# A change to a kernel

A Trainium2 kernel in raw Bass. Each change is traced through the code before it is run; then its result is given, and at the end why.

## The inputs

From the reference program:

~~~python
D_MODEL = 1024
BATCH = 1
SEQ = 256
DEPTH = 2
HEAD_DIM = 64
N_Q_HEADS = 8
N_KV_HEADS = 2
GQA_GROUP = N_Q_HEADS // N_KV_HEADS
ATTN_WIDTH = N_Q_HEADS * HEAD_DIM
KV_WIDTH = N_KV_HEADS * HEAD_DIM
N_CONV_GROUPS = 8
CONV_WIDTH = N_CONV_GROUPS * HEAD_DIM
MIX_WIDTH = ATTN_WIDTH + CONV_WIDTH
CONV_K = 3
WINDOW = 128
BLOCK = 128
D_FF = 2816
NORM_EPS = 1e-6
Q_END = ATTN_WIDTH
K_END = Q_END + KV_WIDTH
V_END = K_END + KV_WIDTH
CB_END = V_END + CONV_WIDTH
CC_END = CB_END + CONV_WIDTH
CH_END = CC_END + CONV_WIDTH
IN_WIDTH = CH_END
DEPTH_2 = 1
N_META = 16
GRID_W = 64
EPS = 1e-6
MLA_HEADS = 8
MLA_NOPE = 128
MLA_ROPE = 64
MLA_V = 128
MLA_Q_RANK = 256
MLA_KV_RANK = 256
MLA_WIDTH = MLA_HEADS * MLA_V
ROPE_BASE = 10000.0
Q_BLOCK = 128
NA_HEADS = 16
NA_HEAD_DIM = 64
NA_WIDTH = NA_HEADS * NA_HEAD_DIM
NA_WIN_R = 8
NA_WIN_C = 16
D_INNER = MLA_WIDTH + NA_WIDTH
IN_SIZES = (MLA_Q_RANK, MLA_KV_RANK, MLA_ROPE, MLA_WIDTH, NA_WIDTH, NA_WIDTH, NA_WIDTH, NA_WIDTH)
def setup_inputs(seed=0):
    out = dict(first_inputs(seed))
    for name, value in second_inputs(seed + 1).items():
        if name != "x":
            out[name + "_2"] = value
    return out
def setup_inputs(seed=0):
    import zlib
    import numpy as np
    out = dict(_drawn_inputs(seed))
    spreads = {}
    factors = {'attn_sink': 4.513,
     'norm_w_2': 6.012,
     'q_lat_norm_w_2': 8.0,
     'kv_lat_norm_w_2': 8.0,
     'mla_qn_w_2': 8.0,
     'mla_qpe_w_2': 8.0,
     'mla_kn_w_2': 8.0,
     'mla_kpe_w_2': 8.0,
     'na_q_norm_w_2': 8.0,
     'na_k_norm_w_2': 8.0,
     'na_meta_bias_2': 3.65}
    for name, (base, spread) in spreads.items():
        noise = np.random.default_rng([zlib.crc32(name.encode()), seed]).standard_normal(out[name].shape)
        drawn = base * np.exp(spread * noise) if base else spread * noise
        out[name] = jnp.asarray(drawn.astype(out[name].dtype))
    for name, factor in factors.items():
        out[name] = (out[name] * factor).astype(out[name].dtype)
    return out
~~~

## The kernel

This version passes the check below. Parts that the changes do not touch are left out, as marked.

~~~python
from contextlib import ExitStack
import numpy as np
import concourse.bass as bass
from concourse import mybir
F32 = mybir.dt.float32
F32R = mybir.dt.float32r
ACT = mybir.ActivationFunctionType
ALU = mybir.AluOpType
AX_X = mybir.AxisListType.X
P = 128
D = 1024
KT = D // P
T = 256
META = 16
TM = T + META
# ... lines 16 to 20 left out
HEADS, HD, BLK = 8, 64, 128
QT = HEADS * HD // P
CT = 4
MH, MN, MR = 8, 128, 64
NH = 16
GW, WR, WC = 64, 4, 16
QC, KC = 32, 40
HS = TM + 48
KW = KC * WR
NW = META + KW
NK = META + T + META
EDGE = META + 16 * WR
RELR, RELC = 15, 31
SLOTS = 4
PRIME = 1
LEAD = SLOTS - 1
PT8 = 8 * P
ASIDE = {('gu1', 1): 48, ('gu1', 2): 8, ('gu2', 1): 48, ('gu2', 2): 40, ('qkv', 1): 16}
HALF = FT // 2
PTD = HALF * P
# ... lines 41 to 46 left out
        self.pieces, self.start, self.before, self.w8, self.cols = pieces, start, before, w8, cols
# ... lines 48 to 52 left out
    phases, before, w8 = {}, [0] * SLOTS, 0
# ... lines 54 to 58 left out
        before = [b + u for b, u in zip(before, slot_uses(pieces, start))]
# ... lines 60 to 70 left out
def mla_outputs():
    outs, piece = [], 0
    for kinds in ([("kv", 0)], [("kv", 1)], [("kpe", 0)], [("ql", 0)], [("ql", 1)], [("gate", 0)],
                  [("uv", t) for t in range(3)], [("kn", h) for h in range(4)], [("gate", 1)],
                  [("kn", h) for h in range(4, 8)], [("gate", 2)], [("uv", 3 + t) for t in range(3)],
                  [("qn", h) for h in range(4)], [("gate", 3)], [("qn", h) for h in range(4, 8)], [("gate", 4)],
                  [("qpe", j) for j in range(MH // 2)], [("gate", 5)], [("gate", 6)], [("gate", 7)]):
# ... lines 78 to 82 left out
    outs = [("naq", j, base + j) for j in range(8)]
# ... lines 84 to 93 left out
NORM_WIDTH = {"kv": 256, "kpe": 64, "ql": 256, "kn": 128, "qn": 128, "qpe": 64, "naq": 64, "nak": 64}
TOKENS = {"kv": TM, "kpe": TM, "ql": T, "kn": TM, "qn": T, "qpe": T, "naq": T, "nak": TM, "gate": T}
# ... lines 96 to 99 left out
HEAD_GAIN = {"kv": 0, "ql": 2, "kn": 4, "qn": 5, "kpe": 6, "qpe": 7, "naq": 8, "nak": 9}
SMALL = G_HEAD + 10
def build(nc, xT, metaT, w8, wd, small, mats, btab, rope, colmask, metabias, relbias, out):
    with ExitStack() as ctx:
        def sem(name):
# ... lines 105 to 110 stand in the diff
        wlo = sb("w_lo", [P, SLOTS, PTD], F32R)
        sb("h_hi_phase", [P, 48])
        hhi = sb("h_hi", [P, KT * HS], F32R)
        hlo = sb("h_lo", [P, KT * HS], F32R)
        sq = sb("squares", [P, 2, TM])
        h32 = sb("h_32", [P, 4, TM])
        sg = sb("silu_gate", [P, 2, T])
        g32 = sb("gated_32", [P, 2, T])
        lnv = sb("ln_mean", [P, 2, TM])
        acc = lnv[:, 1]
        rs = sb("rstd", [P, 2, TM])
        s_all = sb("scores_sb", [P, 4 * TM])
        pr_all = sb("probs", [P, 4 * TM])
        PT = sb("probs_T", [P, 4, 3 * BLK])
        S, Pr = (a[:, 0:6 * BLK].rearrange("p (s c) -> p s c", s=2) for a in (s_all, pr_all))
# ... lines 126 to 131 left out
        rop = sb("rope_sb", [P, 2, TM])
# ... lines 133 to 142 left out
        ident, ones64, rot = mat[:, 0, :], mat[:, 1, :], mat[:, 2, :]
        with ExitStack() as first:
# ... lines 145 to 158 left out
        with ExitStack() as second:
            sb("y_hi_phase", [P, 48], F32, second)
            yhi = sb("y_hi", [P, 16 * T], F32R, second)
            ylo = sb("y_lo", [P, 16 * T], F32R, second)
            k_all = sb("k_heads", [P, 8 * NK], F32, second)
            kn = k_all[:, 0:8 * TM].rearrange("p (h c) -> p h c", h=8)
            kna = k_all[:].rearrange("p (h c) -> p h c", h=8)
            qn = sb("q_heads", [P, 8, T], F32, second)
            qp = sb("q_rope", [P, MH // 2, T], F32, second)
            V = sb("v_heads", [P, 3, D], F32, second)
            kp = sb("k_rope", [P, TM], F32, second)
# ... lines 170 to 181 stand in the diff
        bank = [ctx.enter_context(nc.psum_tensor(f"bank{i}", [P, 512], F32)) for i in range(8)]
        SCORE, SCORES, TRANS, OUT, SUM, XSUM = 4, (4, 5), (6, 7), 1, 7, 6
        raw_full = [sem(f"raw_full{s}") for s in range(SLOTS)]
        hi_ready = [sem(f"hi_ready{s}") for s in range(SLOTS)]
        lo_ready = [sem(f"lo_ready{s}") for s in range(SLOTS)]
# ... lines 187 to 208 left out
        sc_done, nm_done, sink_set = sem("sc_done"), sem("nm_done"), sem("sink_set")
        exp_done, den_done, rec_done = sem("exp_done"), sem("den_done"), sem("rec_done")
        tr_done, pt_done, pv_done = sem("tr_done"), sem("pt_done"), sem("pv_done")
        pn_done = sem("pn_done")
        fx_done = sem("fx_done")
        fin_set, wsq_step, w6_set = sem("fin_set"), sem("wsq_step"), sem("w6_set")
        wsum_done, xsum_done = sem("wsum_done"), sem("xsum_done")
# ... lines 216 to 221 stand in the diff
        nav_copied, nav_turned = sem("nav_copied"), sem("nav_turned")
        silu_all = sem("silu_all_done")
        th_done = sem("th_done")
        fill_taken = sem("fill_taken")
# ... lines 226 to 235 left out
        def unit(v0, step, hh):
            return v0 + 2 * step + hh
        U0 = LAYERS * HEADS
        STEPS0 = LAYERS * QT
        NA0 = U0 + 2 * MH
# ... lines 241 to 251 left out
        def score_bank(step, hh, mla):
            at = step % 2 * NW
            return bank[2 * (step % 2) + hh][:, 0:TM] if mla else bank[hh][:, at:at + NW]
        def key_window(b):
            return slice(0, NW) if b == 0 else slice(NK - NW, NK)
        def probs_window(v):
            at = 0 if v % 4 < 2 else NK - NW - EDGE
# ... lines 259 to 265 left out
        def _(sp):
# ... lines 267 to 271 left out
            def load(src, cols, slot, count):
                sp.wait_ge(lo_ready[slot], count - 1)
                sp.dma_start(raw[:, slot, 0:cols], src).then_inc(raw_full[slot], 16)
            def load_phase(name, l, ffn=None):
                ph = PHASES[name]
                def piece(i, j):
                    src = w8[l * W8_LAYER + (ph.w8 + i) + j * SLOTS] if ffn is None else \
# ... lines 279 to 306 left out
            def load_bias(step):
                p, b, s0 = step // 2, step % 2, 2 * (step % 2)
                if step >= 2:
                    sp.wait_ge(rel_ready, 2 * (step - 1))
                for r in range(WR):
                    t, c = r // 2, r % 2 * GW + QC * b
                    src = relbias[2 * p:2 * p + 2, c:c + QC, 2 - 2 * t:6 - 2 * t, :].rearrange("h c r k -> c h (r k)")
                    sp.dma_start(raw[r::WR, s0:s0 + 2, PT8:PT8 + T], src).then_inc(rel_loaded[b], 16)
# ... lines 315 to 319 left out
            for piece in range(FILL0, SECOND):
                load2(piece)
                step = piece - FILL0 - LEAD
# ... lines 323 to 329 left out
        def _(pool):
# ... lines 331 to 342 left out
            def add_squares(q, weighted=False):
                for k in range(KT - 1):
                    pool.wait_ge(sq_done[k % 2], q * 4 + k // 2 + 1)
                    if weighted:
                        dst = wsq if k else wacc
                        if k:
                            pool.wait_ge(wsq_step, 2 * k - 1)
                        pool.tensor_scalar(dst, sq[:, k % 2, 0:T], w6[:, k:k + 1], None, ALU.mult).then_inc(wsq_step, 1)
# ... lines 351 to 359 left out
            def final_gains():
                pool.tensor_tensor(g67, sml[:, 6 * KT:7 * KT], sml[:, 7 * KT:8 * KT], ALU.mult)
                pool.tensor_tensor(w6, sml[:, 6 * KT:7 * KT], sml[:, 6 * KT:7 * KT], ALU.mult).then_inc(fin_set, 1)
# ... lines 363 to 365 left out
            def meta_squares():
                pool.wait_ge(c_loaded, C_LOADS)
                pool.tensor_tensor(msq, xm, xm, ALU.mult).then_inc(msq_step, 1)
# ... lines 369 to 371 left out
            def meta_normed():
# ... lines 373 to 376 left out
                pool.tensor_tensor(hm, hm, sml[:, 7 * KT:8 * KT].unsqueeze(2).broadcast_to([P, KT, META]), ALU.mult)\
# ... lines 378 to 380 left out
            pool.dma_start(rop[:], rope).then_inc(c_loaded, 16)
# ... lines 382 to 385 left out
            pool.dma_start(x[:, :, T:TM], metaT).then_inc(c_loaded, 16)
# ... lines 387 to 389 left out
            for l in range(LAYERS):
# ... lines 391 to 393 left out
                for jj in range(CT):
# ... lines 395 to 400 left out
                    for n, at in enumerate((yj, yb[:], yc[:])):
                        pool.tensor_scalar(at, u[:, 2 - n:T + 2 - n], tap[2 - n], None, ALU.mult).then_inc(y_step, 1)
# ... lines 403 to 406 left out
                    pool.wait_ge(y_step, c * 6 + (5 + PRIME))
                    pool.tensor_tensor(yj, yj, rs[:, 0, 0:T], ALU.mult).then_inc(y_step, 1)
                if l == 0:
                    meta_normed()
                add_squares(3 * l + 2)
# ... lines 412 to 417 stand in the diff
            pool.memset(Prn[:, 0:2, NW:EDGE + P], 0.0)
            pool.memset(Prn[:, 2:4, 0:NK - NW - EDGE], 0.0)
            for step in range(NH):
                p, b, s0 = step // 2, step % 2, 2 * (step % 2)
                two = slice(s0, s0 + 2)
                if step >= 2:
                    pool.wait_ge(nm_done, U0 + 2 * MH + 2 * (step - 1))
                at_meta, at = (0, META) if b == 0 else (KW, 0)
                pool.tensor_copy(rel[:, two, at_meta:at_meta + META], metab[:, 2 * p:2 * p + 2, :])
                pool.wait_ge(rel_loaded[b], 64 * (step // 2 + 1))
# ... lines 428 to 435 left out
        def _(act):
# ... lines 437 to 439 left out
            def split(slot, cols, count, at=0):
                act.wait_ge(raw_full[slot], count * 16)
                act.wait_ge(w_used[slot], count - 1)
                act.activation(whi[:, slot, at:at + cols], raw[:, slot, 0:cols], ACT.Copy).then_inc(hi_ready[slot], 1)
# ... lines 444 to 450 left out
            def square(p, src):
                act.activation(sq[:, p, 0:src.shape[-1]], src, ACT.Square).then_inc(sq_done[p], 1)
# ... lines 453 to 456 left out
            def final_norm():
                act.wait_ge(hm_step, 2)
                act.activation(hm_hi, hm, ACT.Copy).then_inc(hm_hi_done, 1)
# ... lines 460 to 471 left out
            def high(q, k, slot):
                act.wait_ge(h32_done, (q - 1) * KT + k + 1)
                act.activation(hhi[:, bass.ds(k * HS, T)], h32[:, slot, 0:T], ACT.Copy).then_inc(h_hi, 1)
# ... lines 475 to 477 left out
            def gate_up(name, nxt, l, w, ahead):
                n11 = l * (2 * HALF) + w * HALF
                act.preload_act_table(ACT.Silu)
                def lap(j, last, done=0):
                    for r in range(SLOTS):
# ... lines 483 to 490 left out
                        else:
                            act.wait_ge(g_mul[p], count + PRIME)
                            f = j * 2 + p if not last else FT - 2 + p
                            act.activation(ghi[:, f, :], g32[:, p], ACT.Copy).then_inc(g_hi[p], 1)
# ... lines 495 to 531 left out
            def pt_first(l, p):
                for hh in range(2):
                    u = 2 * p + hh
                    act.wait_ge(tr_done, l * HEADS + u + 1)
                    act.activation(PT[:, u % 4], bank[TRANS[hh]][:, 0:3 * BLK], ACT.Copy).then_inc(pt_done, 1)
            def out_high(l, p):
                act.wait_ge(pv_done, l * HEADS + 2 * p + 2)
                act.activation(ghi[:, p, :], bank[OUT][:, 0:T], ACT.Copy).then_inc(mix_hi, 1)
            def mix_high(l, jj):
                act.wait_ge(m_done, l * CT + jj + (1 + PRIME))
                act.activation(ghi[:, 4 + jj, :], m32[:, jj % 2], ACT.Copy).then_inc(mix_hi, 1)
            def conv(l):
                for i in range(CONV):
                    q, odd = divmod(i, 2)
                    if i == 2:
# ... lines 547 to 552 left out
                        act.activation(rs[:, 0, T:TM], lnv[:, 0, T:TM], ACT.Exp, scale=-0.5).then_inc(ms_done, 1)
# ... lines 554 to 579 left out
            for p in range(2):
                act.wait_ge(x_loaded[p], 16)
                for k in range(p * KT // 2, (p + 1) * KT // 2):
                    act.activation(hhi[:, k * HS:k * HS + T], x[:, k, 0:T], ACT.Copy, scale=sml[:, k:k + 1]).then_inc(h_hi, 1)
# ... lines 584 to 611 left out
            def y_high(y):
                act.wait_ge(y_done, y + 1)
                act.activation(yhi[:, y * T:(y + 1) * T], g32[:, y % 2], ACT.Copy).then_inc(y_hi, 1)
            def nav_copy(outs, i):
# ... lines 616 to 619 left out
                b, dst = bank[out_bank(outs, i)], PT[:, j % 2]
                act.activation(dst[:, META:META + T].rearrange("p (c r) -> p r c", r=WR),
                               b[:, 0:T].rearrange("p (r c) -> p r c", r=WR), ACT.Copy)
                act.activation(dst[:, 0:NK].rearrange("p (a m) -> p a m", m=META)[:, 0:NK // META:NK // META - 1],
                               b[:, T:TM].unsqueeze(1).broadcast_to([P, 2, META]), ACT.Copy).then_inc(nav_copied, 1)
            def projections(outs, st):
                for n in range(len(outs) + 4):
# ... lines 627 to 632 left out
                    if n in st["normed"]:
# ... lines 634 to 637 left out
                        square(m % 2, bank[n % 4][:, 0:TOKENS[outs[n][0]]])
                    g = st["done_at"].get(n - LAG - 1)
                    if g is not None and outs[st["groups"][g][0]][0] in latw:
                        for i in st["groups"][g]:
                            kind, k, _ = outs[i]
                            c = st["latent"][i]
                            act.wait_ge(pj_taken, st["n0"] + i + 1)
                            off, wid, step = latw[kind]
                            act.activation(yhi[:, off + k * step:off + k * step + wid], h32[:, c, 0:wid],
                                           ACT.Copy).then_inc(h_hi, 1)
                    i = n - LAG
                    g = st["done_at"].get(i)
                    if g is not None:
                        members = st["groups"][g]
                        kind = outs[members[0]][0]
                        m = st["normed"][members[-1]]
                        act.wait_ge(sq_used[m % 2], m // 2 + 1)
                        if g - st["g0"] >= 2:
                            act.wait_ge(pj_taken, st["n0"] + st["groups"][g - 2][-1] + 1)
# ... lines 657 to 662 stand in the diff
                               accum_out=sums[:, v % 32:v % 32 + 1]).then_inc(exp_done, 1)
            def mla_attention():
                for i in range(MH + 3):
                    if i < MH:
                        for hh in range(2):
                            v = unit(0, i, hh)
                            exps(v, score_bank(i, hh, True), Pr4[:, v % 4], 1.0)
                        gate_tanh(i, sgate[:, i])
                    if 1 <= i <= MH:
                        for hh in range(2):
                            v = unit(0, i - 1, hh)
                            act.wait_ge(tr_done, U0 + v + 1)
                            act.activation(PT[:, v % 4], bank[4 + hh][:, 0:3 * BLK], ACT.Copy).then_inc(pt_done, 1)
# ... lines 676 to 683 left out
            def pair_probs_T(p):
                for hh in range(2):
                    act.wait_ge(tr_done, NA0 + 2 * p + hh + 1)
                    act.activation(PT[:, hh::2, 0:2 * BLK], bank[4 + hh][:].rearrange("p (t c) -> p t c", t=2),
                                   ACT.Copy).then_inc(pt_done, 1)
            def na_attention():
                for p in range(PAIRS):
# ... lines 691 to 693 left out
                    for v in range(2 * MH + 4 * p, 2 * MH + 4 * p + 4):
# ... lines 695 to 711 left out
        def _(dve):
            for s in (*lo_ready, *gate_scaled, *up_scaled, *g_mul, *x_ready, cc_done, u_done, m_done):
                dve.sem_inc(s, PRIME)
            def split(slot, cols, count, at=0):
                dve.wait_ge(hi_ready[slot], count)
                dve.tensor_tensor(wlo[:, slot, at:at + cols], raw[:, slot, 0:cols],
                                  whi[:, slot, at:at + cols].bitcast(F32), ALU.subtract).then_inc(lo_ready[slot], 1)
# ... lines 719 to 728 left out
            def low(q, k, slot):
# ... lines 730 to 733 left out
            def final_norm():
                dve.wait_ge(hm_hi_done, 1)
                dve.tensor_tensor(hm_lo, hm, hm_hi.bitcast(F32), ALU.subtract).then_inc(hm_lo_done, 1)
                dve.wait_ge(h_lo, 7 * KT)
                dve.wait_ge(rstd_done, 7)
                for k in range(KT + 1):
                    if k < KT:
                        dve.scalar_tensor_tensor(out=h32[:, k % 4, 0:T], in0=x[:, k, 0:T], scalar=g67[:, k:k + 1],
                                                 in1=rs[:, 0, 0:T], op0=ALU.mult, op1=ALU.mult).then_inc(h32_done, 1)
                    if k > 0:
                        low(7, k - 1, (k - 1) % 4)
            def final_x(k):
                if k == 0:
                    dve.wait_ge(rstd_done, 8)
                dve.scalar_tensor_tensor(out=x[:, k, 0:T], in0=x[:, k, 0:T], scalar=sml[:, 6 * KT + k:6 * KT + k + 1],
                                         in1=rs6, op0=ALU.mult, op1=ALU.mult).then_inc(fx_done, 1)
            def gate_up(name, nxt, l, w, q, ahead):
                n11 = l * (2 * HALF) + w * HALF
                def lap(j, last, done=0):
                    for r in range(SLOTS):
# ... lines 754 to 764 left out
                        else:
# ... lines 766 to 769 left out
                            dve.tensor_tensor(g32[:, p], g32[:, p], sg[:, p], ALU.mult).then_inc(g_mul[p], 1)
# ... lines 771 to 781 left out
            def down(name, nxt, l, q):
                def lap(j, last):
                    for r in range(SLOTS):
                        i = r if not last else DN - SLOTS + r
                        split_ahead(name, nxt, l, i, j, last)
                        if r % 2:
# ... lines 788 to 790 left out
                            dve.scalar_tensor_tensor(out=xo, in0=bank[4 + p][:, 0:T], scalar=0.5, in1=xo,
                                                     op0=ALU.mult, op1=ALU.add).then_inc(x_ready[p], 1)
# ... lines 793 to 798 left out
            def qkv(l):
                rstd = rs[:, 0, 0:T]
                dst = [q32[:, j, :] for j in range(QT)] + [k32[:], m32[:, 0, :]]
                dve.wait_ge(rstd_done, l * 3 + 2)
                for i in range(QKV):
                    dve.wait_ge(w_used[PHASES["qkv"].slot(i)], uses("qkv", i, l))
                    if i == QT:
                        dve.scalar_tensor_tensor(out=dst[i], in0=bank[i % 4][:, 0:T], scalar=HD ** -0.5, in1=rstd,
                                                 op0=ALU.mult, op1=ALU.mult).then_inc(qkv_done, 1)
                    else:
                        dve.tensor_tensor(dst[i], bank[i % 4][:, 0:T], rstd, ALU.mult).then_inc(qkv_done, 1)
# ... lines 810 to 816 left out
                dve.tensor_tensor(rs[:, 1, 0:T], rstd, rstd, ALU.mult).then_inc(rs2_done, 1)
# ... lines 818 to 823 left out
            def neg_max_first(l, p):
                dve.wait_ge(sink_set, l * QT + p + 1)
                dve.wait_ge(sc_done, l * HEADS + 2 * p + 2)
# ... lines 827 to 846 left out
            def mix_low(l, n, src):
                k = MIX_ORDER[n]
                dve.wait_ge(mix_hi, l * 8 + n + 1)
                dve.tensor_tensor(glo[:, k, :], src, ghi[:, k, :].bitcast(F32), ALU.subtract).then_inc(mix_lo, 1)
            def gated(l, jj):
# ... lines 852 to 854 left out
                dve.tensor_tensor(m32[:, jj % 2], conv_bank(jj, 2), ya[:, jj % 2], ALU.mult).then_inc(m_done, 1)
            def conv(l):
                dve.wait_ge(b_loaded, 16)
                dve.wait_ge(const_set, 2)
                for i in range(CONV):
# ... lines 860 to 871 left out
                    if kind == 0:
# ... lines 873 to 875 left out
                        dve.tensor_tensor(cc32[:], bank[2][:, 0:T], rs[:, 1, 0:T], ALU.mult).then_inc(cc_done, 1)
                    if kind == 1:
# ... lines 878 to 880 left out
                        dve.tensor_tensor(u[:, 2:T + 2], bank[3][:, 0:T], cc32[:], ALU.mult).then_inc(u_done, 1)
# ... lines 882 to 904 left out
            for hh in range(2):
                at = G_SINK + hh * QT
                ins = dve.tensor_scalar(neg_sink[:, 0, hh:hh + 1], sml[:, at:at + 1], -1.0, None, ALU.mult)
            ins.then_inc(sink_set, 1)
            for p in range(2):
                dve.wait_ge(x_loaded[p], 16)
                for k in range(p * KT // 2, (p + 1) * KT // 2):
                    h = slice(k * HS, k * HS + T)
                    dve.wait_ge(h_hi, k + 1)
                    dve.scalar_tensor_tensor(out=hlo[:, h], in0=x[:, k, 0:T], scalar=sml[:, k:k + 1],
                                             in1=hhi[:, h].bitcast(F32), op0=ALU.mult, op1=ALU.subtract).then_inc(h_lo, 1)
# ... lines 916 to 928 left out
            for kind, factor in (("qn", MLA_SCALE), ("qpe", MLA_SCALE), ("naq", HD ** -0.5)):
                gain = G_HEAD + HEAD_GAIN[kind]
                dve.tensor_scalar(sml[:, gain:gain + 1], sml[:, gain:gain + 1], factor, None, ALU.mult)
            dve.reduce_sum(vmask[:], ident[:, P - META:P], AX_X).then_inc(second_set, 1)
            final_norm()
            dve.wait_ge(second_set, 1)
            def split2(piece):
                if piece < SECOND:
                    split(piece % SLOTS, PT8, uses2(piece))
            def normed_dst(kind, k, c):
# ... lines 939 to 945 stand in the diff
                dve.scalar_tensor_tensor(out=sgate[:, j], in0=sg[:, count % 2], scalar=1.0, in1=gate,
                                         op0=ALU.add, op1=ALU.mult).then_inc(taken, 1)
            def y_product(y, o):
                if y >= 2:
                    dve.wait_ge(y_lo, y - 1)
                dst, gate = g32[:, y % 2], sgate[:, y % 8]
                if y >= 8:
                    o = o.rearrange("p (c r) -> p r c", r=WR)
                    dst, gate = (a.rearrange("p (r c) -> p r c", r=WR) for a in (dst, gate))
                dve.scalar_tensor_tensor(out=dst, in0=o, scalar=0.5, in1=gate,
                                         op0=ALU.mult, op1=ALU.mult).then_inc(y_done, 1)
            def y_low(y):
                dve.wait_ge(y_hi, y + 1)
                dve.tensor_tensor(ylo[:, y * T:(y + 1) * T], g32[:, y % 2],
                                  yhi[:, y * T:(y + 1) * T].bitcast(F32), ALU.subtract).then_inc(y_lo, 1)
            def projections(outs, st):
                for n in range(len(outs) + LAG + 3):
                    pieces = st["pieces"].get(n, [])
                    late = [st["late"][n]] if n in st["late"] else []
                    i = n - LAG - 2
                    if i in st["ropes"]:
                        c, nt = st["ropes"][i], TOKENS[outs[i][0]]
                        dst = kp[:] if outs[i][0] == "kpe" else qp[:, outs[i][1], :]
                        dve.wait_ge(rot_done, c + 1)
# ... lines 970 to 976 stand in the diff
                    for piece in pieces[0:1]:
                        split2(piece + LEAD)
                    g = st["done_at"].get(n - LAG - 1)
                    if g is not None and outs[st["groups"][g][0]][0] in latw:
                        for i in st["groups"][g]:
                            kind, k, _ = outs[i]
                            c = st["latent"][i]
                            off, wid, step = latw[kind]
                            dve.wait_ge(h_hi, 8 * KT + c + 1)
                            dve.tensor_tensor(ylo[:, off + k * step:off + k * step + wid], h32[:, c, 0:wid],
                                              yhi[:, off + k * step:off + k * step + wid].bitcast(F32), ALU.subtract)\
                               .then_inc(h_lo, 1)
                    g = st["done_at"].get(n - LAG)
                    if g is not None:
                        dve.wait_ge(rstd_done, 8 + g + 1)
                        for i in st["groups"][g]:
                            kind, k, _ = outs[i]
                            c = st["latent"].get(i, st["ropes"].get(i))
                            if i in st["ropes"] and c >= 2:
                                dve.wait_ge(rope_done, c - 1)
                            gain = G_HEAD + HEAD_GAIN[kind] + (k if kind in latw else 0)
                            nt = TOKENS[kind]
                            if kind == "naq":
                                parts = [(qn[:, k].rearrange("p (c r) -> p r c", r=WR),
                                          *(a[:, 0:T].rearrange("p (r c) -> p r c", r=WR)
                                            for a in (bank[i % 4], rs[:, g % 2])))]
                            elif kind == "nak":
                                meta_out = kna[:, k].rearrange("p (a m) -> p a m", m=META)
                                parts = [(kna[:, k, META:META + T].rearrange("p (c r) -> p r c", r=WR),
                                          *(a[:, 0:T].rearrange("p (r c) -> p r c", r=WR)
                                            for a in (bank[i % 4], rs[:, g % 2]))),
                                         (meta_out[:, 0:NK // META:NK // META - 1],
                                          *(a[:, T:TM].unsqueeze(1).broadcast_to([P, 2, META])
# ... lines 1010 to 1015 stand in the diff
                                    in1=rstd, op0=ALU.mult, op1=ALU.mult)
                            ins.then_inc(pj_taken, 1)
                    i = n - LAG - 2
                    if 0 <= i < len(outs) and outs[i][0] == "nav":
                        j = outs[i][1]
                        dve.wait_ge(nav_turned, j + 1)
                        dve.tensor_copy(V[:, :, j * P:(j + 1) * P],
                                        bank[out_bank(outs, i)][:, 0:3 * P].rearrange("p (t c) -> p t c", t=3))\
                           .then_inc(pj_taken, 1)
                    i = n - LAG
                    if 0 <= i < len(outs):
                        kind, k, _ = outs[i]
                        if kind == "uv":
# ... lines 1029 to 1031 left out
                            if tt < 2:
                                dve.tensor_copy(v_out, v_in).then_inc(pj_taken, 1)
                            else:
                                dve.tensor_scalar(v_out, v_in, vmask[:], None, ALU.mult).then_inc(pj_taken, 1)
                        if kind == "gate":
                            wait_output(dve, outs, i)
# ... lines 1038 to 1045 stand in the diff
                dve.reciprocal(rec[:, c:c + 2], sums[:, c:c + 2]).then_inc(rec_done, 1)
                dve.wait_ge(rec_done, STEPS0 + v // 2 + 1)
                for hh in range(2):
                    pr = probs(v + hh)
                    dve.tensor_scalar(pr, pr, rec[:, c + hh:c + hh + 1], None, ALU.mult).then_inc(pn_done, 1)
            def mla_attention():
                for i in range(MH + 3):
                    if 1 <= i <= MH:
# ... lines 1054 to 1056 left out
                    if i < MH:
                        for hh in range(2):
                            c = unit(0, i, hh)
                            dve.wait_ge(sc_done, U0 + c + 1)
                            dve.tensor_reduce(nm[:, c:c + 1], score_bank(i, hh, True), AX_X, ALU.max, negate=True)\
# ... lines 1062 to 1072 left out
            def pair_neg_max(p):
                for t in range(2):
                    for hh in range(2):
                        i = 4 * p + 2 * t + hh
                        c = (2 * MH + i) % 32
                        if t == 0:
                            dve.wait_ge(sc_done, NA0 + 4 * p + 3 + hh)
                        dve.wait_ge(rel_ready, i + 1)
                        dve.tensor_tensor_reduce(Sn[:, i % 4], score_bank(t, hh, False), rel[:, i % 4], -1.0, 3.0e38,
# ... lines 1082 to 1122 left out
        def _(pe):
# ... lines 1124 to 1215 left out
            def scores_first(l, p):
# ... lines 1217 to 1220 left out
                for q, k in ((slice(0, BLK), slice(0, BLK)), (slice(BLK, T), slice(0, T))):
                    for hh in range(2):
# ... lines 1223 to 1225 left out
                        if q.start:
                            mm.then_inc(sc_done, 1)
# ... lines 1228 to 1319 left out
            def run(outs, n, st_n0):
# ... lines 1321 to 1346 left out
                elif kind in ("kn", "qn", "qpe"):
                    src, wid, step = latw["kv" if kind == "kn" else "ql"]
                    if k % 4 == 0:
                        begin(piece)
                    if k == 0:
                        pe.wait_ge(h_lo, 8 * KT + (2 if kind == "kn" else 4))
# ... lines 1353 to 1368 left out
                else:
# ... lines 1370 to 1381 left out
                    if f == 0:
                        for kp_ in range(3):
                            begin(piece - 3 + kp_)
                            for ft in range(4):
                                if kp_ == 0 and k == 0 and ft == 3:
                                    pe.wait_ge(pj_taken, st_n0 + n - 2)
# ... lines 1388 to 1394 left out
            def sums_of(outs, st, n):
                g = st["done_at"].get(n)
                if g is not None:
# ... lines 1398 to 1401 left out
                    for a, i in enumerate(st["groups"][g]):
                        m = st["normed"][i]
                        sum_squares(m % 2, 28 + m // 2 + 1, a == 0, i == st["groups"][g][-1], TOKENS[kind],
                                    6 + g % 2, lhs)
            def projections(outs, st):
                for n in range(len(outs) + LAG + 2):
                    if n < len(outs):
                        if n >= 4:
                            pe.wait_ge(pj_taken, st["n0"] + min(n - 3, 16 if outs is NA else n))
                        run(outs, n, st["n0"])
                    if outs is NA and 0 <= n - LAG - 1 < len(outs) and outs[n - LAG - 1][0] == "nav":
                        turn_values(outs, n - LAG - 1)
                    if outs is NA and n == LAG:
                        pe.wait_ge(y_done, 8)
                    inner = n < len(outs) and (outs[n][0] == "gate" or outs[n][0] == "nav" and outs[n][1] % 4 == 0)
                    if not inner:
                        sums_of(outs, st, n - LAG)
                    i = n - LAG - 1
                    if i in st["ropes"]:
                        c, nt = st["ropes"][i], TOKENS[outs[i][0]]
# ... lines 1422 to 1438 stand in the diff
                    pe.wait_ge(pn_done, U0 + v + 1)
                    if step >= 1:
                        pe.wait_ge(pt_done, U0 + v - 1 + PRIME)
                    for n, c in enumerate(KEYS):
                        tr = pe.transpose(bank[4 + hh][:, n * BLK:(n + 1) * BLK], Pr4[:, v % 4, c:c + BLK], ident)
                    tr.then_inc(tr_done, 1)
            def mla_values(step):
                p, t = step // 2, step % 2
                if t == 0 and p >= 2:
                    pe.wait_ge(y_done, 2 * p - 2)
                for hh in range(2):
                    v, h, at = unit(0, step, hh), 2 * p + hh, hh * T + t * P
                    pe.wait_ge(pt_done, U0 + v + (1 + PRIME))
                    for n in range(3):
                        mm = pe.matmul(bank[6 + p % 2][:, at:at + P], V[:, n, h * P:(h + 1) * P],
                                       PT[:, v % 4, n * BLK:(n + 1) * BLK], start=n == 0, stop=n == 2)
                    mm.then_inc(pv_done, 1)
            def mla_attention():
                for i in range(MH + 2):
                    if i < 2:
                        pe.wait_ge(pj_taken, len(MLA) - 1 + i)
                    if i < MH:
# ... lines 1461 to 1463 left out
                    if 1 <= i <= MH:
                        mla_transposes(i - 1)
            def pair_scores(p):
                for t in range(2):
                    for hh in range(2):
                        if t == 0 and p >= 1:
                            pe.wait_ge(nm_done, NA0 + 4 * p - 1 + hh)
                        r = slice(hh * HD, (hh + 1) * HD)
                        pe.matmul(score_bank(t, hh, False), qn[r, p, t * P:(t + 1) * P], kna[r, p, key_window(t)],
                                  start=True, stop=True).then_inc(sc_done, 1)
# ... lines 1474 to 1481 left out
            def pair_values(p):
# ... lines 1483 to 1485 left out
                if p == 0:
                    pe.wait_ge(pj_taken, len(MLA) + len(NA))
# ... lines 1488 to 1496 left out
            def fill(m, ks):
                piece = FILL0 + m
                if ks[0] == 0:
# ... lines 1500 to 1502 left out
                    else:
                        pe.wait_ge(pj_taken, len(MLA) + 23 + m)
                    if m == 8:
                        pe.wait_ge(y_lo, 8)
                for k in ks:
                    xh, xl = hcols(k) if m < 8 else (yhi[:, k * T:(k + 1) * T], ylo[:, k * T:(k + 1) * T])
# ... lines 1509 to 1511 left out
            def last_pair(o, k):
                slot, y = (FILL0 + FILL + o) % SLOTS, slice((8 + k) * T, (9 + k) * T)
# ... lines 1514 to 1517 left out
                mm = product(bank[o][:, 0:T], slot, k, yhi[:, y], ylo[:, y], k == 0, k == KT - 1)
# ... lines 1519 to 1532 left out
                for k in range(EARLY):
                    last_pair(1, k)
            def y_tiles(o, slot, y0):
                for k in range(KT):
                    y = slice((y0 + k) * T, (y0 + k + 1) * T)
# ... lines 1538 to 1544 stand in the diff
            na_attention()
            for k in range(EARLY, KT):
                for o in range(2):
                    last_pair(o, k)
            for o in range(2, 8):
# ... lines 1550 to 1558 left out
def mid_outputs(outs, n):
    before = 0 if outs is MLA else sum(not ends_piece(MLA, i) for i in range(len(MLA)))
    return before + sum(not ends_piece(outs, i) for i in range(n + 1))
def structure(outs, n0, g0, m0, base):
    st = {"n0": n0, "g0": g0, "groups": {}, "done_at": {}, "normed": {}, "latent": {}, "ropes": {}, "pieces": {}, "late": {}}
    g, seen = g0, base
    for n, (kind, k, piece) in enumerate(outs):
# ... lines 1566 to 1568 left out
        seen = piece + 1
        if kind in NORM_WIDTH:
# ... lines 1571 to 1573 left out
            if kind in ("kpe", "qpe"):
# ... lines 1575 to 1580 left out
MLA, NA = mla_outputs(), na_outputs()
# ... lines 1582 to 1587 left out
def by_output(w):
    t = tiles(w)
    kt, nt = t.shape[:2]
# ... lines 1591 to 1632 left out
    for n, (kind, _, _) in enumerate(MLA):
# ... lines 1634 to 1653 left out
    same = (i[:, None] // 64 == i[None] // 64)
# ... lines 1655 to 1669 left out
    at = [((np.arange(6)[None, :, None] + 5 - half) * RELC + WC - 1 + c[None, None, :] - c[:, None, None])
          for half in range(2)]
# ... lines 1672 to 1687 left out
~~~

## The check

Each version is built for the chip and then run in the instruction-level simulator with its race detector on. The run must end, and the outputs must be finite and agree with the reference within bounds. A version can fail by a data race, a semaphore race, a deadlock, NaN or inf, wrong values, a read of memory that it has not written, or a refusal by the build. The simulator fills memory that was never written with NaN and refuses most reads of bytes that still belong to an earlier tile. The race detector takes semaphore waits and drains, with what follows from them, as order. Queue order serves between TensorE's matmuls and transposes, except in the row-tile case below; on another engine it does not order a compute instruction's write after an earlier compute instruction's read, whatever the distance. It also counts as data races, when nothing orders them, two engines on one PSUM bank and 32-partition quadrant, reads included; two matmuls from different row tiles of one tiling mode into one bank and quadrant; and two Pool instructions in which different Q7 cores both read or both write the same 16 partitions, the cores being counted from each operand's start partition. A wait on an engine's compute instruction covers its earlier compute instructions. Most reads of SBUF or PSUM bytes last written under another tensor's name are refused, padding included.

## Change 1, to the kernel above

~~~diff
--- before.py
+++ after.py
@@ -105,6 +105,11 @@
             return ctx.enter_context(nc.semaphore(name))
         def sb(name, shape, dt=F32, stack=ctx):
             return stack.enter_context(nc.sbuf_tensor(name, shape, dt))
+        with ExitStack() as mirror:
+            sb("below_h_32", [P, KT * TM + 3 * SLOTS * PTD + 48 + 2 * KT * HS + 2 * TM], F32, mirror)
+            kn_hi_a = sb("key_high_a", [P, 4, TM], F32R, mirror)
+            sb("below_scores", [P, 4 * T + 4 * TM], F32, mirror)
+            kn_hi_b = sb("key_high_b", [P, 4, TM], F32R, mirror)
         x = sb("x_res", [P, KT, TM])
         raw = sb("w_raw", [P, SLOTS, PTD])
         whi = sb("w_hi", [P, SLOTS, PTD], F32R)
@@ -170,12 +175,30 @@
             sgate = sb("silu_all", [P, 8, T], F32, second)
             rel_all = sb("rel_bias", [P, 4 * NW], F32, second)
             rel = rel_all[:].rearrange("p (s c) -> p s c", s=4)
+        with ExitStack() as third:
+            sb("below_k_heads", [P, 48 + 32 * T], F32, third)
+            kn_lo = sb("key_low", [P, 8 * NK], F32R, third)[:, 0:8 * TM].rearrange("p (h c) -> p h c", h=8)
+            qn_lo = sb("query_low", [P, 8, T], F32R, third)
+            sb("below_k_rope", [P, 4 * T + 3 * D], F32, third)
+            kp_lo = sb("rope_key_low", [P, TM], F32R, third)
+            sb("below_rope_key_high", [P, 9 * T], F32, third)
+            kp_hi = sb("rope_key_high", [P, TM], F32R, third)
         g67, w6 = fin[:, 0:KT], fin[:, KT:2 * KT]
         wacc, wsq, w6_last = s_all[:, 0:T], s_all[:, T:2 * T], pr_all[:, 0:P]
         rs6 = rel_all[:, 0:T]
         xm = x[:, :, T:TM]
         msq, hm = (h32[:, i, 0:KT * META].rearrange("p (k c) -> p k c", k=KT) for i in (3, 2))
         hm_hi, hm_lo = (a[:].rearrange("p (k c) -> p k c", k=KT)[:, :, T:TM] for a in (hhi, hlo))
+        def key_high(h):
+            return (kn_hi_a, kn_hi_b)[h // 4][:, h % 4, :]
+        def query_high(h):
+            return yhi[:, (8 + h) * T:(9 + h) * T]
+        def turned_query(h):
+            return ylo[:, (8 + h) * T:(9 + h) * T]
+        def low_rows(hh):
+            return slice((1 - hh) * MR, (2 - hh) * MR)
+        def high_rows(hh):
+            return slice(hh * MR, (hh + 1) * MR)
         QL0 = 2 * HS
         KEYS = (0, BLK, TM - BLK)
         latw = {"kv": (0, TM, HS), "ql": (QL0, T, T)}
@@ -216,6 +239,7 @@
         msq_step, ms_ln, ms_done = sem("msq_step"), sem("ms_ln"), sem("ms_done")
         hm_step, hm_hi_done, hm_lo_done = sem("hm_step"), sem("hm_hi_done"), sem("hm_lo_done")
         pj_done, pj_taken = sem("pj_done"), sem("pj_taken")
+        rope_hi, qk_lo = sem("rope_hi"), sem("qk_lo")
         rot_done, rt_done, rope_done = sem("rot_done"), sem("rt_done"), sem("rope_done")
         rel_loaded = [sem(f"rel_loaded{p}") for p in range(4)]
         rel_ready = sem("rel_ready")
@@ -412,6 +436,21 @@
                 if l == LAYERS - 1:
                     pool.tensor_copy(w6_last, w6[:, KT - 1:KT].broadcast_to([P, P])).then_inc(w6_set, 1)
                 add_squares(3 * l + 3, l == LAYERS - 1)
+            def low_part(dst, src, high):
+                pool.tensor_tensor(dst, src, high, ALU.subtract).then_inc(qk_lo, 1)
+            pool.wait_ge(rope_hi, 1)
+            low_part(kp_lo[:], kp[:], kp_hi[:].bitcast(F32))
+            for n, (kind, h, _) in enumerate(MLA):
+                if kind in ("kn", "qn"):
+                    a, low, high = (kn, kn_lo, key_high) if kind == "kn" else (qn, qn_lo, query_high)
+                    pool.wait_ge(pj_taken, n + 1)
+                    low_part(low[:, h, :], a[:, h, :], high(h).bitcast(F32))
+            for h in range(MH):
+                rows = high_rows(h % 2)
+                pool.wait_ge(qk_lo, 1 + 2 * MH + h)
+                pool.wait_ge(rope_hi, 1 + h + 1)
+                low_part(turned_query(h)[low_rows(h % 2)], qp[rows, h // 2, :], turned_query(h)[rows].bitcast(F32))
+            pool.wait_ge(qk_lo, 1 + 3 * MH)
             pool.wait_ge(fx_done, KT)
             pool.wait_ge(c_loaded, C_LOADS)
             pool.wait_ge(tr_done, U0 + 2 * MH)
@@ -657,6 +696,15 @@
                         rstd(bank[6 + g % 2][:, 0:TOKENS[kind]], g % 2, NORM_WIDTH[kind], TOKENS[kind], 8 + g + 1)
                     for piece in pieces[1:] + late:
                         split2(piece + LEAD)
+                    if outs is MLA and n == 8:
+                        act.wait_ge(rope_done, 1)
+                        act.activation(kp_hi[:], kp[:], ACT.Copy).then_inc(rope_hi, 1)
+                    if outs is MLA and 0 <= n - 4 < len(outs) and outs[n - 4][0] == "qpe":
+                        p = outs[n - 4][1]
+                        act.wait_ge(rope_done, p + 2)
+                        for hh in range(2):
+                            rows = high_rows(hh)
+                            act.activation(turned_query(2 * p + hh)[rows], qp[rows, p, :], ACT.Copy).then_inc(rope_hi, 1)
             def exps(v, src, dst, scale):
                 act.wait_ge(nm_done, U0 + v + 1)
                 act.activation(dst, src, ACT.Exp, bias=nm[:, v % 32:v % 32 + 1], scale=scale,
@@ -939,7 +987,7 @@
                 if kind in latw:
                     return h32[:, c, 0:TOKENS[kind]]
                 if kind in ("kpe", "qpe"):
-                    return S[:, c % 2, 0:TOKENS[kind]]
+                    return PT[:, c % 2, 0:TOKENS[kind]]
                 return {"kn": kn, "qn": qn}[kind][:, k, :]
             def silu(count, j, gate, taken):
                 dve.wait_ge(th_done, count + 1)
@@ -970,7 +1018,7 @@
                         if c > 0:
                             dve.wait_ge(rope_done, c)
                         dve.tensor_tensor(Pr[:, 0, 0:nt], bank[SCORE][:, 0:nt], rop[:, 1, 0:nt], ALU.mult)
-                        dve.tensor_tensor(Pr[:, 1, 0:nt], S[:, c % 2, 0:nt], rop[:, 0, 0:nt], ALU.mult)\
+                        dve.tensor_tensor(Pr[:, 1, 0:nt], PT[:, c % 2, 0:nt], rop[:, 0, 0:nt], ALU.mult)\
                            .then_inc(rt_done, 1)
                         dve.wait_ge(rt_done, c + 1)
                         dve.tensor_tensor(dst, Pr[:, 0, 0:nt], Pr[:, 1, 0:nt], ALU.add).then_inc(rope_done, 1)
@@ -1010,6 +1058,9 @@
                                             for a in (bank[i % 4], rs[:, g % 2])))]
                             else:
                                 parts = [(normed_dst(kind, k, c), bank[i % 4][:, 0:nt], rs[:, g % 2, 0:nt])]
+                                if kind in ("kn", "qn"):
+                                    high = key_high(k) if kind == "kn" else query_high(k)
+                                    parts += [(high, *parts[0][1:])]
                             for dst, src, rstd in parts:
                                 ins = dve.scalar_tensor_tensor(
                                     out=dst, in0=src, scalar=sml[:, gain:gain + 1],
@@ -1038,8 +1089,8 @@
                             dve.tensor_copy(sgate[:, k], bank[i % 4][:, 0:T]).then_inc(pj_taken, 1)
                     for piece in pieces[1:] + late:
                         split2(piece + LEAD)
-                    if outs is MLA and 8 <= n < 8 + KT:
-                        final_x(n - 8)
+                    if outs is NA and 2 <= n < 2 + KT:
+                        final_x(n - 2)
             def normalise(v, probs):
                 c = v % 32
                 dve.wait_ge(exp_done, U0 + v + 2)
@@ -1422,17 +1473,20 @@
                         pe.wait_ge(pj_taken, st["n0"] + i + 1)
                         if c >= 1:
                             pe.wait_ge(rt_done, c)
-                        pe.matmul(bank[SCORE][:, 0:nt], rot, S[:, c % 2, 0:nt], start=True, stop=True)\
+                        pe.matmul(bank[SCORE][:, 0:nt], rot, PT[:, c % 2, 0:nt], start=True, stop=True)\
                           .then_inc(rot_done, 1)
             def mla_scores(step):
                 p, tok = step // 2, slice(step % 2 * P, (step % 2 + 1) * P)
+                pe.wait_ge(qk_lo, 1 + 2 * MH + 2 * p + 2)
                 for hh in range(2):
+                    h, o = 2 * p + hh, score_bank(step, hh, True)
                     if step >= 2:
                         pe.wait_ge(exp_done, U0 + unit(0, step, hh) - 3)
-                    pe.matmul(score_bank(step, hh, True), qn[:, 2 * p + hh, tok], kn[:, 2 * p + hh, :], start=True, stop=False)
-                for hh in range(2):
-                    r = slice(hh * MR, (hh + 1) * MR)
-                    pe.matmul(score_bank(step, hh, True), qp[r, p, tok], kp[r, :], start=False, stop=True).then_inc(sc_done, 1)
+                    pe.matmul(o, query_high(h)[:, tok], key_high(h), start=True, stop=False)
+                    pe.matmul(o, query_high(h)[:, tok], kn_lo[:, h, :], start=False, stop=False)
+                    pe.matmul(o, qn_lo[:, h, tok], key_high(h), start=False, stop=False)
+                    pe.matmul(o, turned_query(h)[:, tok], kp_hi[:], start=False, stop=False)
+                    pe.matmul(o, turned_query(h)[:, tok], kp_lo[:], start=False, stop=True).then_inc(sc_done, 1)
             def mla_transposes(step):
                 for hh in range(2):
                     v = unit(0, step, hh)
@@ -1538,7 +1592,6 @@
                     mm = product(o, slot, k, yhi[:, y], ylo[:, y], k == 0, k == KT - 1)
                 mm.then_inc(w_used[slot], 1)
             projections(MLA, ST_MLA)
-            pe.wait_ge(rope_done, 1 + MH // 2)
             mla_attention()
             projections(NA, ST_NA)
             pe.wait_ge(pj_taken, len(MLA) + 20)
~~~

### Trace

1. Hunks in diff order.
- Allocation head: `mirror` names `key_high_a`, `key_high_b` over low SBUF bytes.
- `third` names `key_low`, `query_low`, `rope_key_low`, `rope_key_high` over `second`; row and tile helpers are added.
- Semaphores `rope_hi`, `qk_lo`.
- Pool: 1 + 16 + 8 subtractions, before the wait on `fx_done`.
- ACT projections: high copies of `kp` (n = 8) and of `qp`.
- DVE: the rope input goes to `PT` instead of `S`; `kn`/`qn` get a second, F32R result; `final_x` moves from MLA 8..15 to NA 2..9.
- PE: `rot` reads `PT`; `mla_scores` has five matmuls per head; the wait on `rope_done` goes.

2. Does `mirror` land where intended? Ahead of `h_32` stand x (KT*TM), three weight buffers (3*SLOTS*PTD), 48, hhi and hlo (2*KT*HS), and squares (2*TM). That is exactly `below_h_32`, and `key_high_a` has the 4*TM of `h32`. Then sg 2T, g32 2T, lnv 2TM and rs 2TM make `4 * T + 4 * TM`, so `key_high_b` is `scores_sb`. All sizes are multiples of 8 words, so no padding shifts them.

3. `third`: 48 + 16T + 16T reaches `k_heads`; 8*NK and 8T match `k_heads` and `q_heads`; 4T + 3D skips `q_rope` and `V`; TM is `k_rope`. Next come `sgate` (8T) and T of `rel_all`, so `kp_hi` takes words 256..527 of the 704 there. `rs6` is words 0..255, untouched. This matters because `final_x` now reads `rs6` later.

4. Are the `h32` latents still needed when `key_high_a` is written? MLA order is kv 0-1, kpe 2, ql 3-4, gate 5, uv 6-8, kn 9-12, gate 13, kn 14-17, and so on to 38. Slots 2 and 3 hold ql. DVE's low step for ql is at iteration 4+LAG+1, ahead of gate 0's take in that iteration. PE for output 9 waits `pj_taken` for n-3 = 6, which follows that low step. DVE's kn write follows the `rstd_done` that comes from this matmul. So the DVE write after its own read is ordered by waits, not by queue order. ACT's read is ordered by DVE's `dve.wait_ge(h_hi, 8 * KT + c + 1)`. Names hold: `h32` is not read again for latents.

5. `key_high_b` over `s_all`: earlier contents are `wacc`/`wsq`. Their PE sums precede `rstd_done` 8, and every group waits 8+g+1, at least 9. The rope buffer `S` would have clashed, and all three of its uses move to `PT[:, c % 2]`. For c >= 2, `dve.wait_ge(rope_done, c - 1)` orders the rewrite after both readers, since the rope waits `rot_done`. MLA's ACT writes to `PT` wait `tr_done`, which descends from DVE's normalise. Width 272 fits 384.

6. Does `pj_taken` n+1 mean output n is written, when DVE issues two writes? The increment sits on the last `ins`, the high part; a wait covers the earlier full-precision one. Groups are consecutive outputs, so counts follow output order. Pool then computes `kn_lo = kn - high` in place, element for element; nobody reads `kn` afterwards. `qn_lo` and `kp_lo` are the same, and `kp`'s other reader, ACT, finished at `rope_hi` 1.

7. The queries: `yhi` tiles 8..15 start at 2048; latents end at 640 + 512 = 1152. `ylo` likewise. NA writes tiles 8 and up only after attention work that follows the PE reads. So there is no overlap.

8. The Pool moves across partitions: for even h, input rows are 0-63 and output rows 64-127; for odd h, the reverse. Counted from operand starts, core 0 then writes partitions 64-79, which core 4 wrote in the full-width steps. Is that a Q7 race? `pool.wait_ge(qk_lo, 1 + 2 * MH + h)` asks 17 before h = 0, that is all earlier steps, 18 before h = 1, 24 before h = 7; 25 is awaited before later Pool work. The check counts such instructions as a data race when nothing orders them, and this wait orders them. Both inputs start on the same partition.

9. `rope_hi` counts: 1 for kp, then 2p+hh+2. Pool asks h+2 for head h: 2, 3, ... 9. Correct.

10. Can ACT's new waits lock? At n = 8 it wants rope 1, done at DVE iteration 4+LAG. ACT's loop of len+4 with `n - LAG - 1` implies LAG at most 3, so that is iteration 7 or less, which needs only ACT iterations already issued. For qpe at output i = n-4, the rope is at DVE iteration n-2+LAG, at worst n+1, at its head. That needs `rot_done` from PE iteration n and DVE iteration n, which needs ACT's rstd and splits of iteration n; both are issued above the new wait. The last qpe is output 35, n = 39, inside 43. LAG's own line is left out, yet every admissible value works.

11. Pool lock: it now stays in MLA until the last rope, and nothing in MLA waits for later Pool work. It then waits `fx_done` KT, which DVE reaches in NA iteration 9. `rel_ready` is needed only in `pair_neg_max` and by SP's bias loads after FILL0. No cycle is visible.

12. PE scores: `qk_lo` of 17 + 2p + 2 gives 19 for steps 0 and 1, 25 for 6 and 7. It covers all kn, qn and kp, and both heads of pair p. Increments come from Pool alone, with waits between, so no foreign increment can meet the wait. `kp_hi` is covered through Pool's wait on `rope_hi`.

13. The removed wait on `rope_done` also guarded bank 4 against transposes while DVE reads `rot`. `pe.wait_ge(pn_done, U0 + v + 1)` remains; that DVE instruction comes after all ropes. ACT's `exps` over `Pr` waits `nm_done`, also later DVE work.

14. Arithmetic: `turned_query` holds the high part on the head's own half and the low part on the other. `kp` carries the same key on both halves, as the old code's `qp[r]`·`kp[r]` for both hh shows. So K = 128 against `kp_hi` and `kp_lo` gives all four products. Nope drops low·low only, as a split product does. Only the first matmul has `start=True`, each head has its own bank, and all are full-height tiles. Operands are F32R on both sides; 272 columns is below 512.

15. `final_x` moved: `x` and `rs6` stay intact meanwhile, and Pool's `rel` writes follow `fx_done` KT. `kp_hi` is overwritten by `rel` after `tr_done` U0+2*MH, which is after all scores on PE.

16. Weighing: no fault was found. The riskiest access is the Pool write into the opposite half, closed by `pool.wait_ge(qk_lo, 1 + 2 * MH + h)`; next is the aliasing of `h32`, closed by the `pj_taken` chain. Left-out lines (LAG, `Sn`, output stage) keep some doubt. The forecast is a pass.

Verdict before the run: it passes the check (chance of passing: 82 in 100).

### Result

The version passed the check. It also gave the right result on a Trainium2 chip.

## Why change 1 passed

A near version failed with a data race:

~~~text
RaceCondition: Serialization hazard (Pool instruction with Q7 core 4 writing SBUF partitions 64-79 then Pool instruction with Q7 core 0 writing SBUF partitions 64-79): the earlier instruction is Pool instruction #150 and engine Pool is only synchronized with Pool instructions through #133 when the current instruction issues; two Q7 cores both reading, or both writing, the same 16 SBUF partitions at the same time can corrupt data and hang the Pool engine (seen on trn2 hardware). Make the Pool engine wait for the earlier instruction's completion before it issues the current one.
Earlier instruction:
[cut]
~~~

From that version to this one:

~~~diff
--- before.py
+++ after.py
@@ -448,6 +448,8 @@
             for h in range(MH):
                 rows = high_rows(h % 2)
+                pool.wait_ge(qk_lo, 1 + 2 * MH + h)
                 pool.wait_ge(rope_hi, 1 + h + 1)
                 low_part(turned_query(h)[low_rows(h % 2)], qp[rows, h // 2, :], turned_query(h)[rows].bitcast(F32))
+            pool.wait_ge(qk_lo, 1 + 3 * MH)
             pool.wait_ge(fx_done, KT)
             pool.wait_ge(c_loaded, C_LOADS)
~~~

The place most easily broken is the new Pool subtraction that moves data to the other partition half. The `qn`/`kn` steps are full-width, so core 4 writes partitions 64-79. For h = 0, `low_rows(0)` starts at partition 64, so core 0 writes those same partitions.

The rule is in the check and the message: two Q7 cores may not both write the same 16 partitions unless Pool waits for the earlier instruction. The GPSIMD page of the Trainium skill adds that consecutive Pool instructions are no barrier between cores.

`pool.wait_ge(qk_lo, 1 + 2 * MH + h)` supplies that wait: 17 before h = 0, which is all of 1 + 16 earlier steps, up to 24 before h = 7. `pool.wait_ge(qk_lo, 1 + 3 * MH)` awaits 25 before the full-width work that follows.

The near version lacked exactly these two waits. The message bears on the first; the second is not tested alone, and the later wait on `tr_done` already follows TensorE's wait for `qk_lo` 25. Its message names core 4 then core 0 on 64-79, with Pool synchronized only through #133 when #150 was still open. The gap of 17 matches `kp_lo` plus sixteen `kn`/`qn` steps, so the pair is likely the last `qn` step and h = 0. The other operands are ordered by `pj_taken`, `rope_hi` and `qk_lo`.

The trace in hindsight. Step 8 decided it: it named cores 4 and 0 on partitions 64-79 before the message did, and closed the hazard with the 17, 18 ... 24 and 25 waits. Step 10 rested on a left-out line: LAG was bounded at 3 from the loop length, not read, and that ground is weak, since the printed `n - LAG - 1` on ACT serves only the latent groups. The bound itself follows from TensorE's wait on `pj_taken` for n-3 ahead of output n: output n-4 is taken only after its sums at TensorE iteration n-4+LAG, which must come before iteration n. The pass shows there is no lock in this build, but not LAG's value. Step 11 rested partly on unseen placement of the bias loads, and step 14 inferred from the old `qp[r]`, `kp[r]` matmuls that `kp` stands on both halves; the passing values support that. Recounted and holding: 39 MLA outputs with the last `qpe` at 35, latents ending at 1152 below 2048, `kp_hi` at words 256..527, `qk_lo` 19 to 25 on TensorE. Doubts about `Sn` and the output stage are settled for the check.

To carry over. When a Pool instruction's operand starts at another partition than in earlier Pool work on the same partitions, recount the cores from each operand's start and look for a semaphore wait on the earlier instruction before it, and again before Pool returns to full-width work.
